# A change to a kernel

A Trainium2 kernel in raw Bass. Each change is traced through the code before it is run; then its result is given, and at the end why.

## The inputs

From the reference program:

~~~python
D_MODEL = 1024
BATCH = 1
SEQ = 256
DEPTH = 2
N_MIXERS = 4
EPS = 1e-6
Q_BLOCK = 128
CHUNK = 128
MLA_HEADS = 8
MLA_NOPE = 128
MLA_ROPE = 64
MLA_V = 128
MLA_Q_LORA = 384
MLA_KV_LORA = 256
ROPE_THETA = 10000.0
DIFF_HEADS = 8
DIFF_HD = D_MODEL // (2 * DIFF_HEADS)
MLSTM_HEADS = 8
MLSTM_QK = D_MODEL // 2 // MLSTM_HEADS
MLSTM_V = D_MODEL // MLSTM_HEADS
RET_HEADS = D_MODEL // 256
RET_QK = 256
RET_V = 2 * D_MODEL // RET_HEADS
FFN_HIDDEN = 2816
CONV_W = 3
DEPTH_2 = 1
ATT_HEADS = 8
ATT_HEAD_DIM = 128
ATT_WIDTH = ATT_HEADS * ATT_HEAD_DIM
MOBA_BLOCK = 256
MOBA_TOPK = 3
Q_CHUNK = 128
ROPE_THETA_2 = 500000.0
ROPE_DIM = ATT_HEAD_DIM // 4
GDN_HEADS = 8
GDN_KDIM = 128
GDN_VDIM = 128
GDN_KWIDTH = GDN_HEADS * GDN_KDIM
GDN_VWIDTH = GDN_HEADS * GDN_VDIM
CONV_WIDTH = 4
GDN_CHUNK = 64
NEG = -1e30
IN_COLS = int(sum(IN_SPLITS))
IN_OFFSETS = [int(o) for o in np.cumsum(IN_SPLITS)[:-1]]
_drawn_inputs = setup_inputs
def setup_inputs(seed=0):
    out = dict(first_inputs(seed))
    for name, value in second_inputs(seed + 1).items():
        if name != "x":
            out[name + "_2"] = value
    return out
def setup_inputs(seed=0):
    import zlib
    import numpy as np
    out = dict(_drawn_inputs(seed))
    spreads = {}
    factors = {'ffn_conv_b': 3.934, 'diff_subln_g': 4.383, 'gdn_norm_w_2': 3.041, 'post_norm_w_2': 2.798}
    for name, (base, spread) in spreads.items():
        noise = np.random.default_rng([zlib.crc32(name.encode()), seed]).standard_normal(out[name].shape)
        drawn = base * np.exp(spread * noise) if base else spread * noise
        out[name] = __import__('jax').numpy.asarray(drawn.astype(out[name].dtype))
    for name, factor in factors.items():
        out[name] = (out[name] * factor).astype(out[name].dtype)
    return out
~~~

## The kernel

This version passes the check below. Parts that the changes do not touch are left out, as marked.

~~~python
from contextlib import ExitStack
import math
import numpy as np
import concourse.bass as bass
from concourse import mybir
F32 = mybir.dt.float32
F32R = mybir.dt.float32r
ALU = mybir.AluOpType
ACT = mybir.ActivationFunctionType
AX = mybir.AxisListType
P = 128
TOK = 256
NT = TOK // P
D = 1024
KB = D // P
EPS = 1e-6
HEADS = 8
FFN = 2816
FFN_STEPS = FFN // (2 * P)
PAIRS = HEADS // 2
MLA_QL, MLA_KVL, MLA_ROPE, MLA_NOPE = 384, 256, 64, 128
MLA_QB, MLA_KVB = MLA_QL // P, MLA_KVL // P
MLA_SCALE = (MLA_NOPE + MLA_ROPE) ** -0.5
MLA_DOWN = MLA_QL + MLA_KVL + MLA_ROPE
DIFF_SCALE = 64 ** -0.5
LAM_INIT = 0.8 - 0.6 * math.exp(-0.3)
ATT_SCALE = P ** -0.5
# ... lines 28 to 30 left out
    def __init__(self, name, widths, count, gpsimd_low=(), lagging=()):
        self.name, self.widths, self.count, self.gpsimd_low, self.lagging = name, widths, count, gpsimd_low, lagging
        self.base = {}
def phases():
    every = {k: 1024 for k in range(6)}
    four = {k: 1024 for k in range(4)}
    ph = dict(
        down_a=Phase("down_a", {k: MLA_DOWN for k in range(6)}, 1),
        down_b=Phase("down_b", {k: MLA_DOWN for k in range(2)}, 1),
        mla=Phase("mla", {0: MLA_QB * 256, 1: MLA_KVB * 256, 2: 1024}, HEADS, lagging=(2,)),
        ffn0=Phase("ffn0", every, FFN_STEPS, (3,), (5,)),
        diff=Phase("diff", {k: 1024 for k in (2, 0, 1, 3)}, HEADS, (1, 3), (3,)),
        ffn1=Phase("ffn1", every, FFN_STEPS, (3,), (5,)),
# ... lines 44 to 49 left out
    used = dict.fromkeys(range(6), 0)
# ... lines 51 to 57 left out
    ph["att"].after, ph["out"].after = [ph["out"]], []
    return ph
# ... lines 60 to 67 stand in the diff
NVEC = sum(w for _, w in VEC.values())
FIRST_VEC = VEC["conv"][0]
# ... lines 70 to 72 left out
for _n, _w in (("ident", P), ("upper", P), ("strict_lower", P), ("level1", P), ("level1_t", P),
               ("levels", LEVELS * P), ("ones", P), ("causal", 3 * P), ("dist", NT * TOK),
               ("mla_cos", NT * MLA_ROPE), ("mla_sin", NT * MLA_ROPE), ("mla_rot", TOK),
               ("att_cos", NT * 2 * ROT), ("att_sin", NT * 2 * ROT)):
    _const(_n, _w)
NCONST = sum(w for _, w in CONST.values())
def constants():
    c = np.zeros((P, NCONST), np.float32)
    def put(name, a):
        o, w = CONST[name]
        c[:, o:o + w] = np.asarray(a, np.float32).reshape(P, w)
# ... lines 84 to 112 left out
def lay_out(a):
# ... lines 114 to 116 left out
    def put(name, x):
        o, w = VEC[name]
        v[:, o:o + w] = np.asarray(x).reshape(P, w)
# ... lines 120 to 127 stand in the diff
    put("gdn_gain", channels(f["gdn_norm_w_2"][0]))
    put("conv", f["conv_w_2"][0].reshape(4, 3, HEADS, P).transpose(3, 2, 1, 0))
    taps = np.concatenate([f["ffn_conv_w"], f["ffn_conv_b"][:, None]], 1)
    put("ffn_conv", taps.reshape(2, 4, 2, FFN_STEPS, 2, P).transpose(5, 0, 3, 4, 2, 1))
    slopes = 2.0 ** (-8.0 * np.arange(1, HEADS + 1) / HEADS)
    put("slope", np.broadcast_to(-slopes / DIFF_SCALE, (P, HEADS)))
    put("dt", np.broadcast_to(np.repeat(f["dt_bias_2"][0], 2), (P, 16)))
# ... lines 135 to 145 stand in the diff
    down = np.concatenate([f["mla_w_dq"][0], f["mla_w_dkv"][0]], 1).reshape(KB, P, MLA_DOWN)
    chunks("down_a", {k: down[k:k + 1] for k in range(6)})
    chunks("down_b", {k: down[6 + k:7 + k] for k in range(2)})
    def rows(w):
# ... lines 150 to 156 left out
    for layer in range(2):
        up = f["ffn_w_up"][layer].reshape(KB, P, 2, FFN_STEPS, 2, P)
# ... lines 159 to 178 left out
def build(nc, dram, y_out):
    ph = phases()
    ctx = ExitStack()
    scope = [ctx]
    def sb(name, shape, dt=F32):
        return scope[-1].enter_context(nc.sbuf_tensor(name, shape, dt))
# ... lines 185 to 188 left out
    def sem(name):
        return ctx.enter_context(nc.semaphore(name))
    def sems(prefix, names):
        return {n: sem(f"{prefix}_{n}") for n in names.split()}
    raw = [sb(f"raw{k}", [P, 1024]) for k in range(5)]
    high = [sb(f"high{k}", [P, 1024], F32R) for k in range(5)]
    low = [sb(f"low{k}", [P, 1024], F32R) for k in range(5)]
# ... lines 196 to 209 stand in the diff
    open_scope()
    raw.append(sb("raw5", [P, 1024]))
# ... lines 212 to 218 stand in the diff
    def vcol(name, at=0, width=None):
        o, w = VEC[name]
        if isinstance(at, int):
# ... lines 222 to 227 stand in the diff
        return ap.unsqueeze(1).to_broadcast([P, n, ap.shape[1]])
    landed = [sem(f"landed{k}") for k in range(6)]
    high_done = [sem(f"high_done{k}") for k in range(6)]
    low_done = [sem(f"low_done{k}") for k in range(6)]
    used = [sem(f"used{k}") for k in range(6)]
    def load(sp, p, k, i):
        n, w = p.base[k] + i, p.widths[k]
        src = dram[f"w_{p.name}_{k}"]
        if not (isinstance(n, int) and n == 0):
            sp.wait_ge(low_done[k], n)
        at = slice(i * P, (i + 1) * P) if isinstance(i, int) else bass.ds(i * P, P)
# ... lines 239 to 251 left out
    def refill(split, p, k, i):
        if not (isinstance(i, int) and i == p.count - 1):
            return split(p, k, i + 1)
        for q in p.after:
            if k in q.widths:
                return split(q, k, 0)
# ... lines 258 to 264 left out
    def lo_of(eng, is_gpsimd=False):
        return lambda p, k, i: split_low(eng, is_gpsimd, p, k, i)
    def chunk_ready(pe, p, k, i):
        pe.wait_ge(low_done[k], p.base[k] + i + 1)
    def mm3(pe, out, lhs, rhs, start, stop):
        pe.matmul(out, lhs[0], rhs[0], start=start, stop=False)
        pe.matmul(out, lhs[0], rhs[1], start=False, stop=False)
        return pe.matmul(out, lhs[1], rhs[0], start=False, stop=stop)
    def both(h, l, *at):
# ... lines 274 to 296 stand in the diff
        def __call__(self, ins):
            ins.then_inc(self.s, 1)
            self.k += 1
            assert self.k <= self.per
            self.eng.wait_ge(self.s, self.at + self.k)
    def over(eng, count, body, peel_end=1):
        body(0)
        with eng.Fori(1, count - peel_end) as i:
            body(eng.snap(i))
# ... lines 306 to 315 stand in the diff
                act.wait_ge(*turned(bank))
            if p >= banks:
                act.wait_ge(s["xl"], base + p - banks + 1)
            act.activation(h, src, ACT.Copy, scale=gain).then_inc(s["xh"], 1)
    def evac_split_dve(dve, items, base, s):
# ... lines 321 to 393 stand in the diff
        sp.dma_start(vec[:, 0:FIRST_VEC], dram["vec"][:, 0:FIRST_VEC]).then_inc(g["tables"], 16)
    def start_later_sp(sp):
# ... lines 396 to 401 stand in the diff
    ckh, ckl = sb("ckh", [P, MLA_KVB, TOK], F32R), sb("ckl", [P, MLA_KVB, TOK], F32R)
    rope_pad = sb("rope_pad", [P, NT, P])
# ... lines 404 to 409 left out
    oh, ol = sb("oh", [P, TOK], F32R), sb("ol", [P, TOK], F32R)
    def down_pe(pe):
        for b in range(KB):
# ... lines 413 to 419 stand in the diff
                last = mm3(pe, acc[:, 2 + t, 0:320], x, wslot(k, MLA_QL, MLA_DOWN), b == 0, b == KB - 1)
            last.then_inc(used[k], 1)
        pe.wait_ge(m["cn"], 4)
        pe.wait_ge(m["rope_k"], 3)
        for src, bank, half in ((0, 0, 0), (1, 0, 1), (2, 1, 0), (3, 1, 1), (4, 2, 0), (5, 2, 1)):
# ... lines 425 to 427 left out
            if half:
                last.then_inc(m["turned"], 1)
    latent = sb("latent", [P, NT, 5 * P])
    def latent_items():
        def item(src, bank, half):
            h, l, gain = ((cqh, cql, vcol("q_gain", src, 1)) if src < 3 else (ckh, ckl, vcol("kv_gain", src - 3, 1)))
# ... lines 434 to 436 left out
    def down_act(act):
        split = hi_of(act)
# ... lines 439 to 443 left out
        for t in range(NT):
            act.activation(hn[:, t, MLA_QL:MLA_QL + MLA_KVL], acc[:, 2 + t, 0:MLA_KVL], ACT.Square,
                           accum_out=stat[:, 6 + t:7 + t]).then_inc(m["sq"], 1)
# ... lines 447 to 459 left out
    def down_dve(dve):
        split = lo_of(dve)
# ... lines 462 to 464 left out
        dve.tensor_tensor(mean[:, 4:8], stat[:, 4:8], vcol("norm_scale", 0, 4), ALU.mult).then_inc(m["mean"], 1)
        dve.wait_ge(m["mean"], 1)
        dve.tensor_scalar(mean[:, 4:8], mean[:, 4:8], EPS, None, ALU.add).then_inc(m["mean"], 1)
# ... lines 468 to 472 left out
        dve.tensor_tensor(rope_pad[:, :, MLA_ROPE:P], rope_a[:], rope_b[:], ALU.add).then_inc(m["rope_k"], 1)
        dve.wait_ge(m["root"], 1)
        for t in range(NT):
            dve.tensor_scalar(latent[:, t, 0:MLA_QL], acc[:, t, 0:MLA_QL], stat[:, 12 + t:13 + t], None, ALU.mult).then_inc(m["cn"], 1)
            dve.tensor_scalar(latent[:, t, MLA_QL:5 * P], acc[:, 2 + t, 0:MLA_KVL], stat[:, 14 + t:15 + t], None,
                              ALU.mult).then_inc(m["cn"], 1)
        for k in range(2):
            refill(split, ph["down_b"], k, 0)
        evac_split_dve(dve, latent_items(), 0, m)
        first_of_next(split, ph["down_b"])
    def down_pool(pool):
        pool.wait_ge(m["mean"], 2)
        pool.tensor_tensor(stat[:, 12:16], mean[:, 4:8], power[:, 0:4], ALU.pow).then_inc(m["root"], 1)
    def mla_pe(pe):
        def queries_keys(j):
            chunk_ready(pe, ph["mla"], 0, j)
            chunk_ready(pe, ph["mla"], 1, j)
            if isinstance(j, int) and j == 0:
                pe.wait_ge(m["xl"], 5)
# ... lines 492 to 495 left out
            project_t(pe, W[0][:, TOK:2 * TOK], 1, 256, 0, (ckh, ckl), MLA_KVB).then_inc(m["qk"], 1)
# ... lines 497 to 541 left out
        with pe.Fori(2, HEADS - 1) as r:
            head(pe.snap(r))
# ... lines 544 to 550 stand in the diff
            act.wait_ge(m["qk"], j + 1)
            act.activation(q_sb[:], W[0][:, 0:TOK], ACT.Copy)
            act.activation(k_sb[:], W[0][:, TOK:2 * TOK], ACT.Copy).then_inc(h["qkev"], 1)
        def head(i):
# ... lines 555 to 557 left out
            for t in range(NT):
                last = act.activation(prob[:, t, :], W[2][:, t * TOK:(t + 1) * TOK], ACT.Exp, bias=soft[:, 4 + t:5 + t],
                                      scale=MLA_SCALE, accum_out=soft[:, 8 + t:9 + t])
# ... lines 561 to 577 left out
        split = lo_of(dve)
# ... lines 579 to 605 left out
            dve.tensor_tensor(ol[:], W[3][:, 0:TOK], oh[:], ALU.subtract).then_inc(h["ol"], 1)
# ... lines 607 to 614 left out
    hh = [sb(f"hh{j}", [P, TOK], F32R) for j in range(2)]
    hl = [sb(f"hl{j}", [P, TOK], F32R) for j in range(2)]
    def ffn_pe(pe, layer):
        p = (ph["ffn0"], ph["ffn1"])[layer]
        done = layer * FFN_STEPS
        def up(j, i):
            for gate, bank in ((1, 2 * j), (0, 2 * j + 1)):
                chunk_ready(pe, p, bank, i)
                if not (isinstance(i, int) and i + done == 0):
                    pe.wait_ge(f[j]["g_tap"] if gate else f[j]["v_tap"], 2 * (i + done))
                first = isinstance(i, int) and i == 0 and j == 0 and gate
                project_t(pe, W[bank][:, 0:TOK], bank, arriving=2 * layer + 1 if first else None).then_inc(used[bank], 1)
        def down(j, i, start=False, stop=False):
            chunk_ready(pe, p, 4 + j, i)
            pe.wait_ge(f[j]["hl"], i + done + 1)
            rows_out(pe, 4 + j, hh[j], hl[j], start, stop).then_inc(used[4 + j], 1)
        def step(i):
            up(0, i)
            if not (isinstance(i, int) and i == 0):
# ... lines 634 to 641 stand in the diff
    def ffn_act(act, layer):
        p = (ph["ffn0"], ph["ffn1"])[layer]
        done = layer * FFN_STEPS
        split = hi_of(act)
        def block(j, i, between):
            late = j == 1 and isinstance(i, int) and i == FFN_STEPS - 1
            for value in range(2):
                bank, s = 2 * j + value, f[j]
                act.wait_ge(used[bank], p.base[bank] + i + 1)
                if value and not (isinstance(i, int) and i + done == 0):
                    act.wait_ge(s["h32"], i + done)
                act.activation((cg, cv)[value][j][:], W[bank][:, 0:TOK], ACT.Identity,
                               scale=ffn_taps(layer, i, j, value, 1, 0),
                               bias=ffn_taps(layer, i, j, value, 3, 0)).then_inc((s["g_mid"], s["v_mid"])[value], 1)
                if not late:
                    refill(split, p, bank, i)
            act.wait_ge(f[j]["g_tap"], 2 * (i + done) + 2)
            act.activation(gelu[j][:], cg[j][:], ACT.Gelu_apprx_tanh).then_inc(f[j]["gelu"], 1)
            act.wait_ge(f[j]["h32"], i + done + 1)
            if not (isinstance(i, int) and i + done == 0):
                act.wait_ge(used[4 + j], used_before(i, j))
            act.activation(hh[j][:], h32[j][:], ACT.Copy).then_inc(f[j]["hh"], 1)
            if late:
                for bank in (2 * j, 2 * j + 1):
                    refill(split, p, bank, i)
            between()
        def used_before(i, j):
            return p.base[4 + j] + i
# ... lines 670 to 677 stand in the diff
        p = (ph["ffn0"], ph["ffn1"])[layer]
        done = layer * FFN_STEPS
        split = lo_of(dve)
        def block(j, i):
            last_step = isinstance(i, int) and i == FFN_STEPS - 1
            for value in range(2):
                bank, s = 2 * j + value, f[j]
                mid, tap, c = (s["g_mid"], s["v_mid"])[value], (s["g_tap"], s["v_tap"])[value], (cg, cv)[value][j]
                dve.wait_ge(mid, i + done + 1)
                dve.scalar_tensor_tensor(c[:, 1:TOK], W[bank][:, 0:TOK - 1], ffn_taps(layer, i, j, value, 0, 0),
                                         c[:, 1:TOK], ALU.mult, ALU.add).then_inc(tap, 1)
                dve.wait_ge(tap, 2 * (i + done) + 1)
                dve.scalar_tensor_tensor(c[:, 0:TOK - 1], W[bank][:, 1:TOK], ffn_taps(layer, i, j, value, 2, 0),
                                         c[:, 0:TOK - 1], ALU.mult, ALU.add).then_inc(tap, 1)
                if not (j and last_step):
                    refill(split, p, bank, i)
# ... lines 694 to 703 stand in the diff
            refill(split, p, 4, i)
        over(dve, FFN_STEPS, step)
        refill(split, p, 5, FFN_STEPS - 1)
    def ffn_pool(pool, layer):
        p = (ph["ffn0"], ph["ffn1"])[layer]
        done = layer * FFN_STEPS
        split = lo_of(pool, True)
        def hidden(j, i):
            s = f[j]
            pool.wait_ge(s["gelu"], i + done + 1)
            pool.wait_ge(s["v_tap"], 2 * (i + done) + 2)
# ... lines 715 to 718 left out
            pool.tensor_tensor(hl[j][:], h32[j][:], hh[j][:], ALU.subtract).then_inc(s["hl"], 1)
        def step(i):
            hidden(0, i)
            if not (isinstance(i, int) and i == 0):
                refill(split, p, 5, i - 1)
            refill(split, p, 0, i)
            refill(split, p, 1, i)
            hidden(1, i)
            refill(split, p, 2, i)
            refill(split, p, 3, i)
            refill(split, p, 4, i)
            if isinstance(i, int) and i == FFN_STEPS - 1:
                first_of_next(split, p)
# ... lines 732 to 743 left out
        dve.tensor_scalar(sub[:], vcol("sub_gain"), 1.0 - LAM_INIT, None, ALU.mult)
# ... lines 745 to 755 left out
    def diff_pe(pe):
# ... lines 757 to 770 left out
        def turn_result(i):
            pe.wait_ge(d["on"], i + 1)
            for t in range(NT):
                last = pe.transpose(W[3][:, t * P:(t + 1) * P], onorm[:, t, :], ident)
            last.then_inc(d["ot"], 1)
# ... lines 776 to 783 stand in the diff
            pe.wait_ge(h["qkev"], i + 1 + DIFF_SEEN)
# ... lines 785 to 827 left out
        split = hi_of(act)
# ... lines 829 to 876 left out
        split = lo_of(dve)
# ... lines 878 to 894 left out
            dve.scalar_tensor_tensor(ol[:], W[3][:, 0:TOK], sub[:], oh[:], ALU.mult, ALU.subtract).then_inc(h["ol"], 1)
# ... lines 896 to 942 left out
        split = lo_of(pool, True)
        def result_root(i):
            pool.wait_ge(d["ms"], i + 1)
            pool.tensor_tensor(stat[:, 12:14], mean[:, 4:6], power[:, 0:2], ALU.pow).then_inc(d["root"], 1)
# ... lines 947 to 964 left out
    z_ = sems("z", "pe act dve")
# ... lines 966 to 969 left out
    gdn_gain = sb("gdn_gain", [P, 1])
    obh, obl = sb("obh", [P, HEADS, TOK], F32R), sb("obl", [P, HEADS, TOK], F32R)
# ... lines 972 to 978 stand in the diff
                last = mm3(pe, W[0][:, t * 16:(t + 1) * 16], (xh[:, b, t * P:(t + 1) * P], xl[:, b, t * P:(t + 1) * P]),
                           wslot(4, b * 16, (b + 1) * 16), b == 0, b == KB - 1)
        last.then_inc(used[4], 1)
# ... lines 982 to 988 left out
    def gates_act(act):
        act.wait_ge(z_["dve"], 1)
        act.activation(gate["th"][:], W[0][:, 0:32].rearrange("p (t x) -> p x t", t=NT)[:, 0:8, :], ACT.Tanh,
                       scale=0.5).then_inc(z_["act"], 1)
# ... lines 993 to 1014 left out
        dve.scalar_tensor_tensor(gate["sp"][:], gate["z"][:], 0.0, gate["ln"][:], ALU.max, ALU.add).then_inc(z_["dve"], 1)
# ... lines 1016 to 1020 left out
        dve.tensor_scalar(gdn_gain[:], vcol("gdn_gain"), 0.5, None, ALU.mult).then_inc(z_["dve"], 1)
# ... lines 1022 to 1030 left out
    e_ = sems("e", "turned turned_v sums cums tv grown sq mean root tk back backev dd exp lu be kk mk mt mtev init_g bm init_v "
              "xm tt x t f1 f1ev f2 f2ev f3 f3ev f4 osq oss om oroot on ot o32 oh ol chain")
    tanh_ = [sb(f"tanh{x}", [P, TOK]) for x in range(4)]
    open_scope()
    conv = [sb(f"conv{x}", [P, TOK]) for x in range(3)]
# ... lines 1036 to 1039 left out
    mean8, root8, fac8 = sb("mean8", [P, 8]), sb("root8", [P, 8]), sb("fac8", [P, 8])
    sq = sb("sq", [P, 8, P])
# ... lines 1042 to 1177 left out
    def gate_at(name, j, step=1, chunk=None):
# ... lines 1179 to 1188 left out
        dve.tensor_scalar(mean8[:], ssq[:], 0.25, EPS, ALU.mult, ALU.add).then_inc(e_["mean"], 1)
# ... lines 1190 to 1221 left out
    def init_dve(dve, j):
        dve.wait_ge(e_["mtev"], j + 1)
        chain = Chain(dve, e_["init_v"], 2, j)
        chain(dve.tensor_tensor(bm[:, 1, :, :], mt[:], repeat(cst("level1_t"), 4), ALU.mult))
# ... lines 1226 to 1232 stand in the diff
            pool.wait_ge(e_["mk"], j)
        for e in range(2):
            pool.tensor_tensor(mask_e[:, e, 1, :, :], dec_u[:, 2 * e:2 * e + 2, :], repeat(cst("upper"), NT), ALU.mult)
        last = pool.tensor_tensor(dec_l[:], dec_l[:], repeat(cst("strict_lower"), 4), ALU.mult)
# ... lines 1237 to 1370 left out
        split = hi_of(act)
# ... lines 1372 to 1402 left out
        split = hi_of(act)
# ... lines 1404 to 1462 left out
        split = lo_of(pool, True)
# ... lines 1464 to 1481 left out
        pool.tensor_tensor(obl[:, pair, :], og32[:], obh[:, pair, :], ALU.subtract).then_inc(e_["ol"], 1)
    def gdn_pool(pool):
        split = lo_of(pool, True)
# ... lines 1485 to 1574 left out
        split = hi_of(act)
# ... lines 1576 to 1625 left out
        split = lo_of(dve)
# ... lines 1627 to 1681 left out
    def att_pool(pool):
        split = lo_of(pool, True)
        def head(i):
# ... lines 1685 to 1691 left out
            at = slice(i, i + 1) if isinstance(i, int) else bass.ds(i, 1)
# ... lines 1693 to 1705 left out
    mgh, mgl = sb("mgh", [P, TOK], F32R), sb("mgl", [P, TOK], F32R)
    def out_pe(pe):
# ... lines 1708 to 1714 stand in the diff
                chunk_ready(pe, ph["out"], k, i)
                if not is0(i):
                    pe.wait_ge(freed[0], i + freed[1])
                project_t(pe, W[k][:, 0:TOK], k, x=x).then_inc(used[k], 1)
                if k == 1 and not is0(i):
                    add_output(i - 1, start=isinstance(i, int) and i == 1)
        pe.wait_ge(h["ol"], HEADS + ATT_SEEN)
        pe.wait_ge(t_["zs"], HEADS)
        pe.wait_ge(e_["ol"], PAIRS)
# ... lines 1724 to 1729 left out
        split = hi_of(act)
# ... lines 1731 to 1747 left out
        split = lo_of(dve)
# ... lines 1749 to 1766 left out
    def out_pool(pool):
        split = lo_of(pool, True)
        def group(i):
# ... lines 1770 to 1772 left out
                refill(split, ph["out"], 4, i - 1)
# ... lines 1774 to 1781 stand in the diff
        start_sp(sp)
# ... lines 1783 to 1792 left out
        def load_loop(p):
# ... lines 1794 to 1804 left out
            with sp.Fori(2, p.count) as r:
                i = sp.snap(r)
                order = [*prompt, *p.lagging] if late else [*prompt[:2], *p.lagging, *prompt[2:]]
# ... lines 1808 to 1829 left out
        for p in ph.values():
            if p.name == "gdn":
                load_pairs(p, ph["gdnz"])
# ... lines 1833 to 1841 stand in the diff
        pre_pe(pe, 0)
# ... lines 1843 to 1857 left out
    def _(act):
# ... lines 1859 to 1861 left out
        act.wait_ge(g["tables"], 32)
        pre_act_split(act, 0)
        for k in range(2, 6):
# ... lines 1865 to 1890 stand in the diff
        out_act(act)
# ... lines 1892 to 1928 stand in the diff
        out_dve(dve)
        post_dve(dve, 4, ph["out"], 4)
# ... lines 1931 to 1957 stand in the diff
    import concourse.bacc as bacc
# ... lines 1959 to 1961 left out
    dram = {n[3:]: nc.dram_tensor(n, a.shape, F32, kind="ExternalInput").ap() for n, a in arrays.items()}
# ... lines 1963 to 1966 left out
~~~

## The check

Each version is built for the chip and then run in the instruction-level simulator with its race detector on. The run must end, and the outputs must be finite and agree with the reference within bounds. A version can fail by a data race, a semaphore race, a deadlock, NaN or inf, wrong values, a read of memory that it has not written, or a refusal by the build. The simulator fills memory that was never written with NaN and refuses most reads of bytes that still belong to an earlier tile.

## Change 1, to the kernel above

~~~diff
--- before.py
+++ after.py
@@ -60,8 +60,8 @@
 VEC = {}
 def _vec(name, width):
     VEC[name] = (sum(w for _, w in VEC.values()), width)
-for _n, _w in (("pre_gain", 5 * KB), ("q_gain", MLA_QB), ("kv_gain", MLA_KVB), ("sub_gain", 1),
-               ("gdn_gain", 1), ("norm_scale", 8), ("conv", HEADS * 12), ("ffn_conv", 2 * FFN_STEPS * 16),
+for _n, _w in (("q_gain", MLA_QB), ("kv_gain", MLA_KVB), ("sub_gain", 1),
+               ("gdn_gain", 1), ("norm_scale", 8), ("power", 8), ("conv", HEADS * 12), ("ffn_conv", 2 * FFN_STEPS * 16),
                ("slope", HEADS), ("dt", 2 * HEADS), ("a_log", 2 * HEADS), ("lam", 256),
                ("l2_factor", 8)):
     _vec(_n, _w)
@@ -120,8 +120,6 @@
     def channels(x):
         return x.reshape(-1, P).T
     ng = f["norm_g"]
-    put("pre_gain", np.concatenate([channels(g) for g in (ng[0, 0], ng[0, 2], ng[1, 0], ng[1, 2],
-                                                          f["pre_norm_w_2"][0])], 1))
     put("q_gain", channels(f["mla_q_norm_g"][0]))
     put("kv_gain", channels(f["mla_kv_norm_g"][0]))
     put("sub_gain", channels(f["diff_subln_g"][0]))
@@ -135,11 +133,14 @@
     put("a_log", np.broadcast_to(np.repeat(f["a_log_2"][0], 2), (P, 16)))
     put("lam", np.broadcast_to(f["diff_lambda"][0].reshape(-1), (P, 256)))
     put("norm_scale", np.broadcast_to(np.array([1 / MLA_QL, 1 / MLA_QL, 1 / MLA_KVL, 1 / MLA_KVL, 0, 0, 0, 0]), (P, 8)))
+    put("power", np.full((P, 8), -0.5))
     fac = np.array([0.5 * P ** -0.5, 0.5 * P ** -0.5, 0.5, 0.5] * 2)
     put("l2_factor", np.broadcast_to(fac, (P, 8)))
     out["vec"] = v
-    out["post_gain"] = np.ascontiguousarray(np.broadcast_to(
-        np.stack([ng[0, 1], ng[0, 3], ng[1, 1], ng[1, 3], f["post_norm_w_2"][0]])[:, None], (5, P, D)))
+    post = np.stack([ng[0, 1], ng[0, 3], ng[1, 1], ng[1, 3], f["post_norm_w_2"][0]])
+    pre = np.stack([ng[0, 0], ng[0, 2], ng[1, 0], ng[1, 2], f["pre_norm_w_2"][0]])
+    out["post_gain"] = np.ascontiguousarray(np.broadcast_to(post[:, None], (5, P, D)))
+    out["pre_gain"] = np.ascontiguousarray(np.broadcast_to(pre[:, None], (5, P, D)))
     def chunks(name, parts):
         for slot, x in parts.items():
             out[f"w_{name}_{slot}"] = np.ascontiguousarray(x).reshape(x.shape[0] * P, -1)
@@ -196,14 +197,14 @@
     const = sb("const", [P, NCONST])
     vec = sb("vec", [P, NVEC])
     post_gain = sb("post_gain_sb", [P, D])
+    pre_gain = sb("pre_gain_sb", [P, D])
     hid = sb("hid", [P, NT, D])
     hn = sb("hn", [P, NT, D])
     junk = sb("junk", [P, 512])
     xh = sb("xh", [P, KB, TOK], F32R)
     xl = sb("xl", [P, KB, TOK], F32R)
-    stat = sb("stat", [P, 16])
+    stat = sb("stat", [P, 24])
     mean = sb("mean", [P, 16])
-    power = sb("power", [P, 8])
     v_sb = sb("v_sb", [P, NT, P])
     soft = sb("soft", [P, 16])
     o32 = sb("o32", [P, TOK])
@@ -212,7 +213,8 @@
     high.append(sb("high5", [P, 1024], F32R))
     low.append(sb("low5", [P, 1024], F32R))
     acc = ctx.enter_context(nc.psum_tensor("acc", [P, 4, 512], F32))
-    W = [ctx.enter_context(nc.psum_tensor(f"work{k}", [P, 512], F32)) for k in range(4)]
+    work = ctx.enter_context(nc.psum_tensor("work", [P, 4, 512], F32))
+    W = [work[:, k, :] for k in range(4)]
     def cst(name, shape=None, **dims):
         o, w = CONST[name]
         return const[:, o:o + w] if shape is None else const[:, o:o + w].rearrange(shape, **dims)
@@ -222,6 +224,7 @@
             return vec[:, o + at:o + at + (width or w)]
         return vec[:, bass.ds(at + o, width)]
     ident = cst("ident")
+    power = vcol("power")
     def spread(ap, n):
         return ap.unsqueeze(2).to_broadcast([P, ap.shape[1], n])
     def repeat(ap, n):
@@ -274,23 +277,27 @@
         return h[at], l[at]
     def wslot(k, a, b):
         return high[k][:, a:b], low[k][:, a:b]
-    SPLIT_ORDER = [0, 2, 4, 6, 1, 3, 5, 7]
     def project_t(pe, out, k, width=P, offset=0, x=None, blocks=KB, arriving=None):
         x = x or (xh, xl)
-        order = range(blocks) if arriving is None else SPLIT_ORDER
-        for n, b in enumerate(order):
-            if arriving is not None:
-                pe.wait_ge(n_["xl"], KB * arriving + max(n + 1, 5))
+        for b in range(blocks):
+            if arriving is not None and b % 4 == 0:
+                pe.wait_ge(n_["xl"], 4 * arriving + 2 + b // 2)
             o = b * width + offset
-            last = mm3(pe, out, wslot(k, o, o + P), (x[0][:, b, :], x[1][:, b, :]), n == 0, n == blocks - 1)
+            last = mm3(pe, out, wslot(k, o, o + P), (x[0][:, b, :], x[1][:, b, :]), b == 0, b == blocks - 1)
+        return last
+    def rows_of_tile(pe, t, k, oh, ol, start, stop):
+        for half in range(2):
+            c = half * 512
+            last = mm3(pe, acc[:, 2 * t + half, :], (oh[:, t * P:(t + 1) * P], ol[:, t * P:(t + 1) * P]),
+                       wslot(k, c, c + 512), start, stop)
         return last
     def rows_out(pe, k, oh, ol, start, stop):
         for t in range(NT):
-            for half in range(2):
-                c = half * 512
-                last = mm3(pe, acc[:, 2 * t + half, :], (oh[:, t * P:(t + 1) * P], ol[:, t * P:(t + 1) * P]),
-                           wslot(k, c, c + 512), start, stop)
+            last = rows_of_tile(pe, t, k, oh, ol, start, stop)
         return last
+    def rows_out_end(pe, k, oh, ol):
+        rows_of_tile(pe, 0, k, oh, ol, False, True).then_inc(q_["acc"], 1)
+        rows_of_tile(pe, 1, k, oh, ol, False, True).then_inc(used[k], 1)
     class Chain:
         def __init__(self, eng, s, per, i, seen=0):
             self.eng, self.s, self.per, self.at, self.k = eng, s, per, i * per + seen, 0
@@ -306,10 +313,10 @@
         for i in range(count - peel_end, count):
             body(i)
     g = sems("g", "x tables const")
-    n_ = sems("n", "hid sq mean root hn turned xh xl")
+    n_ = sems("n", "hid sq mean root hn turned xh xl gain")
     h = sems("h", "qkev s mx sm e p pt ptev vev pv oh ol rope roped turned turned_ev")
     DIFF_SEEN, ATT_SEEN = HEADS, 2 * HEADS
-    q_ = sems("q", "sq mean root upd gain")
+    q_ = sems("q", "acc sq mean root upd gain")
     def evac_split_act(act, items, banks, base, s, turned=None):
         for p, (src, gain, h, l, bank) in enumerate(items):
             if turned:
@@ -321,73 +328,128 @@
         for p, (src, gain, h, l, bank) in enumerate(items):
             dve.wait_ge(s["xh"], base + p + 1)
             dve.scalar_tensor_tensor(l, src, gain, h, ALU.mult, ALU.subtract).then_inc(s["xl"], 1)
-    def x_items(n):
-        out = []
-        for p in range(KB):
-            b = SPLIT_ORDER[p]
-            out.append((W[b // 2][:, (b % 2) * TOK:(b % 2 + 1) * TOK], vcol("pre_gain", n * KB + b, 1),
-                        xh[:, b, :], xl[:, b, :], b // 2))
-        return out
+    def turned(t, half):
+        return work[:, 2 * t + half, :].rearrange("p (b k) -> p b k", k=P)
+    def x_part(x, t, half):
+        return x[:, 4 * half:4 * half + 4, t * P:(t + 1) * P]
     def pre_pe(pe, n):
         for t in range(NT):
-            pe.wait_ge(n_["hn"], 2 * n + t + 1)
-            for b in range(KB):
-                last = pe.transpose(W[b // 2][:, (b % 2) * TOK + t * P:(b % 2) * TOK + (t + 1) * P],
-                                    hn[:, t, b * P:(b + 1) * P], ident)
-                if b % 2 and t == NT - 1:
-                    last.then_inc(n_["turned"], 1)
+            for half in range(2):
+                pe.wait_ge(n_["hn"], 4 * n + 2 * t + half + 1)
+                for b in range(4):
+                    at = (4 * half + b) * P
+                    last = pe.transpose(work[:, 2 * t + half, b * P:(b + 1) * P], hn[:, t, at:at + P], ident)
+                last.then_inc(n_["turned"], 1)
+    def cols(half):
+        return slice(512 * half, 512 * half + 512)
+    def pre_square(act, n, t):
+        for half in range(2):
+            if n:
+                act.wait_ge(n_["hid"], 4 * (n - 1) + 2 * t + half + 1)
+            elif half == 0:
+                act.wait_ge(g["x"], 16)
+            c = cols(half)
+            act.activation(hn[:, t, c], hid[:, t, c], ACT.Square, scale=1 / 32,
+                           accum_out=stat[:, 16 + 2 * t + half:17 + 2 * t + half]).then_inc(n_["sq"], 1)
+    def pre_split_act(act, n, t):
+        for half in range(2):
+            act.wait_ge(n_["turned"], 4 * n + 2 * t + half + 1)
+            act.activation(x_part(xh, t, half), turned(t, half), ACT.Copy).then_inc(n_["xh"], 1)
+    def pre_mean(dve, n, t):
+        dve.wait_ge(n_["sq"], 4 * n + 2 * t + 2)
+        dve.tensor_scalar(mean[:, t:t + 1], stat[:, 16 + 2 * t:17 + 2 * t], stat[:, 17 + 2 * t:18 + 2 * t], EPS,
+                          ALU.add, ALU.add).then_inc(n_["mean"], 1)
+    def pre_norm(dve, n, t, half):
+        dve.wait_ge(n_["root"], 2 * n + t + 1)
+        if t == 0 and half == 0:
+            dve.wait_ge(n_["gain"], 16 * (n + 1))
+        c = cols(half)
+        dve.scalar_tensor_tensor(hn[:, t, c], hid[:, t, c], stat[:, 8 + t:9 + t], pre_gain[:, c], ALU.mult,
+                                 ALU.mult).then_inc(n_["hn"], 1)
+    def pre_split_dve(dve, n):
+        for half in range(2):
+            for t in range(NT):
+                dve.wait_ge(n_["xh"], 4 * n + 2 * t + half + 1)
+                dve.tensor_tensor(x_part(xl, t, half), turned(t, half), x_part(xh, t, half),
+                                  ALU.subtract).then_inc(n_["xl"], 1)
+    def pre_pool(pool, n, t):
+        pool.wait_ge(n_["mean"], 2 * n + t + 1)
+        pool.tensor_tensor(stat[:, 8 + t:9 + t], mean[:, t:t + 1], power[:, 0:1], ALU.pow).then_inc(n_["root"], 1)
+    def acc_ready(eng, n, t, p, k):
+        if t == 0:
+            eng.wait_ge(q_["acc"], n + 1)
+        else:
+            eng.wait_ge(used[k], p.base[k] + p.count)
+    def post_square(act, n, t, p, k):
+        acc_ready(act, n, t, p, k)
+        for half in (0, 1):
+            if half == 1:
+                act.wait_ge(q_["upd"], 4 * n + 2 * t + 1)
+            at = 4 * t + 2 * half
+            act.activation(xh[:, at:at + 2, :].rearrange("p b k -> p (b k)"), acc[:, 2 * t + half, :], ACT.Square, scale=1 / 32,
+                           accum_out=stat[:, 20 + 2 * t + half:21 + 2 * t + half]).then_inc(q_["sq"], 1)
+    def post_gained(dve, n, t, p, k):
+        acc_ready(dve, n, t, p, k)
+        if t == 0:
+            dve.wait_ge(q_["gain"], 16 * (n + 1))
+        for half in (1, 0):
+            if half == 0:
+                dve.wait_ge(q_["sq"], 4 * n + 2 * t + 1)
+            dve.tensor_tensor(hn[:, t, cols(half)], acc[:, 2 * t + half, :], post_gain[:, cols(half)],
+                              ALU.mult).then_inc(q_["upd"], 1)
+    def post_mean(dve, n, t):
+        dve.wait_ge(q_["sq"], 4 * n + 2 * t + 2)
+        dve.tensor_scalar(mean[:, 2 + t:3 + t], stat[:, 20 + 2 * t:21 + 2 * t], stat[:, 21 + 2 * t:22 + 2 * t], EPS,
+                          ALU.add, ALU.add).then_inc(q_["mean"], 1)
+    def post_add(dve, n, t):
+        dve.wait_ge(q_["upd"], 4 * n + 2 * t + 2)
+        dve.wait_ge(q_["root"], 2 * n + t + 1)
+        for half in range(2):
+            c = cols(half)
+            dve.scalar_tensor_tensor(hid[:, t, c], hn[:, t, c], stat[:, 10 + t:11 + t], hid[:, t, c], ALU.mult,
+                                     ALU.add).then_inc(n_["hid"], 1)
+    def post_pool(pool, n, t):
+        pool.wait_ge(q_["mean"], 2 * n + t + 1)
+        pool.tensor_tensor(stat[:, 10 + t:11 + t], mean[:, 2 + t:3 + t], power[:, 0:1], ALU.pow).then_inc(q_["root"], 1)
+    def post_act(act, n, p, k):
+        for t in range(NT):
+            post_square(act, n, t, p, k)
+    def post_dve(dve, n, p, k):
+        for t in range(NT):
+            post_gained(dve, n, t, p, k)
+            post_mean(dve, n, t)
+            post_add(dve, n, t)
     def pre_act(act, n):
         for t in range(NT):
-            if n:
-                act.wait_ge(n_["hid"], 2 * (n - 1) + t + 1)
-            elif t == 0:
-                act.wait_ge(g["x"], 16)
-            act.activation(hn[:, t, :], hid[:, t, :], ACT.Square, accum_out=stat[:, t:t + 1]).then_inc(n_["sq"], 1)
+            pre_square(act, n, t)
     def pre_act_split(act, n):
-        evac_split_act(act, x_items(n), 4, KB * n, n_, lambda bank: (n_["turned"], 4 * n + bank + 1))
+        for t in range(NT):
+            pre_split_act(act, n, t)
     def pre_dve(dve, n):
+        pre_mean(dve, n, 0)
+        pre_norm(dve, n, 0, 0)
+        pre_mean(dve, n, 1)
+        pre_norm(dve, n, 0, 1)
+        for half in range(2):
+            pre_norm(dve, n, 1, half)
+    def boundary_act(act, n, p, k):
+        post_act(act, n, p, k)
+        pre_act(act, n + 1)
+        pre_act_split(act, n + 1)
+    def boundary_dve(dve, n, p, k):
+        post_dve(dve, n, p, k)
+        pre_dve(dve, n + 1)
+        pre_split_dve(dve, n + 1)
+    def boundary_pool(pool, n):
         for t in range(NT):
-            dve.wait_ge(n_["sq"], 2 * n + t + 1)
-            dve.tensor_scalar(mean[:, t:t + 1], stat[:, t:t + 1], 1.0 / D, EPS, ALU.mult, ALU.add).then_inc(n_["mean"], 1)
-            dve.wait_ge(n_["root"], 2 * n + t + 1)
-            dve.tensor_scalar(hn[:, t, :], hid[:, t, :], stat[:, 8 + t:9 + t], None, ALU.mult).then_inc(n_["hn"], 1)
-    def pre_dve_split(dve, n):
-        evac_split_dve(dve, x_items(n), KB * n, n_)
-    def pre_pool(pool, n):
+            post_pool(pool, n, t)
         for t in range(NT):
-            pool.wait_ge(n_["mean"], 2 * n + t + 1)
-            pool.tensor_tensor(stat[:, 8 + t:9 + t], mean[:, t:t + 1], power[:, 0:1], ALU.pow).then_inc(n_["root"], 1)
-    def post_act(act, n, p, k):
-        act.wait_ge(used[k], p.base[k] + p.count)
-        for t in range(NT):
-            if t:
-                act.wait_ge(q_["upd"], 2 * n + 1)
-            act.activation(xh[:, 4 * t:4 * t + 4, :].rearrange("p b k -> p (b k)"),
-                           acc[:, 2 * t:2 * t + 2, :].rearrange("p a b -> p (a b)"), ACT.Square,
-                           accum_out=stat[:, 2 + t:3 + t]).then_inc(q_["sq"], 1)
-    def post_dve(dve, n, p, k):
-        dve.wait_ge(q_["gain"], 16 * (n + 1))
-        dve.wait_ge(used[k], p.base[k] + p.count)
-        for t in (1, 0):
-            if t == 0:
-                dve.wait_ge(q_["sq"], 2 * n + 1)
-                dve.tensor_scalar(mean[:, 2:3], stat[:, 2:3], 1.0 / D, EPS, ALU.mult, ALU.add).then_inc(q_["mean"], 1)
-            dve.tensor_tensor(hn[:, t, :], acc[:, 2 * t:2 * t + 2, :].rearrange("p a b -> p (a b)"), post_gain[:],
-                              ALU.mult).then_inc(q_["upd"], 1)
-        dve.wait_ge(q_["sq"], 2 * n + 2)
-        dve.tensor_scalar(mean[:, 3:4], stat[:, 3:4], 1.0 / D, EPS, ALU.mult, ALU.add).then_inc(q_["mean"], 1)
-        dve.wait_ge(q_["upd"], 2 * n + 2)
-        for t in range(NT):
-            dve.wait_ge(q_["root"], 2 * n + t + 1)
-            dve.scalar_tensor_tensor(hid[:, t, :], hn[:, t, :], stat[:, 10 + t:11 + t], hid[:, t, :], ALU.mult,
-                                     ALU.add).then_inc(n_["hid"], 1)
-    def post_pool(pool, n):
-        for t in range(NT):
-            pool.wait_ge(q_["mean"], 2 * n + t + 1)
-            pool.tensor_tensor(stat[:, 10 + t:11 + t], mean[:, 2 + t:3 + t], power[:, 0:1], ALU.pow).then_inc(q_["root"], 1)
-        if n < 4:
-            pool.wait_ge(q_["upd"], 2 * n + 2)
-            pool.dma_start(post_gain[:], dram["post_gain"][n + 1]).then_inc(q_["gain"], 16)
+            pre_pool(pool, n + 1, t)
+        pool.wait_ge(q_["upd"], 4 * n + 4)
+        pool.dma_start(post_gain[:], dram["post_gain"][n + 1]).then_inc(q_["gain"], 16)
+        if n < 3:
+            pool.wait_ge(n_["hn"], 4 * n + 8)
+            pool.dma_start(pre_gain[:], dram["pre_gain"][n + 2]).then_inc(n_["gain"], 16)
     def start_sp(sp):
         sp.dma_start(hid[:], dram["x"].rearrange("(t p) d -> p t d", p=P)).then_inc(g["x"], 16)
         sp.dma_start(const[:, 0:P], dram["const"][:, 0:P]).then_inc(g["tables"], 16)
@@ -396,6 +458,7 @@
         sp.dma_start(const[:, P:NCONST], dram["const"][:, P:NCONST]).then_inc(g["const"], 16)
         sp.dma_start(vec[:, FIRST_VEC:NVEC], dram["vec"][:, FIRST_VEC:NVEC]).then_inc(g["const"], 16)
     def start_pool(pool):
+        pool.dma_start(pre_gain[:], dram["pre_gain"][0]).then_inc(n_["gain"], 16)
         pool.dma_start(post_gain[:], dram["post_gain"][0]).then_inc(q_["gain"], 16)
     m = sems("m", "sq mean root cn turned xh xl krev rope_k qk")
     cqh, cql = sb("cqh", [P, MLA_QB, TOK], F32R), sb("cql", [P, MLA_QB, TOK], F32R)
@@ -413,7 +476,7 @@
             p, k = (ph["down_a"], b) if b < 6 else (ph["down_b"], b - 6)
             chunk_ready(pe, p, k, 0)
             if b == 0:
-                pe.wait_ge(n_["xl"], KB)
+                pe.wait_ge(n_["xl"], 4)
             for t in range(NT):
                 x = (xh[:, b, t * P:(t + 1) * P], xl[:, b, t * P:(t + 1) * P])
                 mm3(pe, acc[:, t, 0:MLA_QL], x, wslot(k, 0, MLA_QL), b == 0, b == KB - 1)
@@ -544,7 +607,7 @@
         head(HEADS - 1)
         chunk_ready(pe, ph["mla"], 2, HEADS - 1)
         pe.wait_ge(h["ol"], HEADS)
-        rows_out(pe, 2, oh, ol, False, True).then_inc(used[2], 1)
+        rows_out_end(pe, 2, oh, ol)
     def mla_act(act):
         split = hi_of(act)
         def take_qk(j):
@@ -634,8 +697,23 @@
                 down(1, i - 1)
             up(1, i)
             down(0, i, start=isinstance(i, int) and i == 0)
-        over(pe, FFN_STEPS, step)
-        down(1, FFN_STEPS - 1, stop=True)
+        step(0)
+        with pe.Fori(1, FFN_STEPS - 1) as r:
+            step(pe.snap(r))
+        last = FFN_STEPS - 1
+        up(0, last)
+        up(1, last)
+        down(1, last - 1)
+        for t in range(NT):
+            for j in range(2):
+                if t == 0:
+                    chunk_ready(pe, p, 4 + j, last)
+                    pe.wait_ge(f[j]["hl"], last + done + 1)
+                rows = rows_of_tile(pe, t, 4 + j, hh[j], hl[j], False, j == 1)
+                if t == 0 and j == 1:
+                    rows.then_inc(q_["acc"], 1)
+                if t == 1:
+                    rows.then_inc(used[4 + j], 1)
     def ffn_taps(layer, i, j, value, tap, lo_, hi_=None):
         at = layer * FFN_STEPS * 16 + (2 * j + value) * 4 + tap
         return vcol("ffn_conv", i * 16 + at, 1)
@@ -670,8 +748,11 @@
         def step(i):
             if isinstance(i, int) and i == FFN_STEPS - 1:
                 first_of_next(split, p)
-            block(0, i, lambda: None if isinstance(i, int) and i == 0 else refill(split, p, 5, i - 1))
-            block(1, i, lambda: refill(split, p, 4, i))
+            end = isinstance(i, int) and i == FFN_STEPS - 1
+            block(0, i, lambda: None if end or isinstance(i, int) and i == 0 else refill(split, p, 5, i - 1))
+            block(1, i, lambda: refill(split, p, 5, i - 1) if end else refill(split, p, 4, i))
+            if end:
+                refill(split, p, 4, i)
         over(act, FFN_STEPS, step)
         refill(split, p, 5, FFN_STEPS - 1)
     def ffn_dve(dve, layer):
@@ -694,10 +775,11 @@
         def step(i):
             last_step = isinstance(i, int) and i == FFN_STEPS - 1
             block(0, i)
-            if not (isinstance(i, int) and i == 0):
+            if not last_step and not (isinstance(i, int) and i == 0):
                 refill(split, p, 5, i - 1)
             block(1, i)
             if last_step:
+                refill(split, p, 5, i - 1)
                 for bank in (2, 3):
                     refill(split, p, bank, i)
                 first_of_next(split, p)
@@ -776,8 +858,10 @@
         def add_output(i):
             chunk_ready(pe, ph["diff"], 3, i)
             pe.wait_ge(h["ol"], i + 1 + DIFF_SEEN)
-            int_ = isinstance(i, int)
-            rows_out(pe, 3, oh, ol, int_ and i == 0, int_ and i == HEADS - 1).then_inc(used[3], 1)
+            if isinstance(i, int) and i == HEADS - 1:
+                rows_out_end(pe, 3, oh, ol)
+            else:
+                rows_out(pe, 3, oh, ol, isinstance(i, int) and i == 0, False).then_inc(used[3], 1)
         def head(i):
             first = isinstance(i, int) and i == 0
             more = not (isinstance(i, int) and i == HEADS - 1)
@@ -972,7 +1056,7 @@
     def flat(t):
         return t[:].rearrange("p h t -> p (h t)")
     def gates_pe(pe):
-        pe.wait_ge(n_["xl"], KB * 5)
+        pe.wait_ge(n_["xl"], 4 * 5)
         chunk_ready(pe, ph["gates"], 4, 0)
         for t in range(NT):
             for b in range(KB):
@@ -1226,7 +1310,7 @@
         chain(dve.tensor_tensor(inv[:, 1, :, :], repeat(ident, 4), bm[:, 1, :, :], ALU.subtract))
     def root_pool(pool, j):
         pool.wait_ge(e_["mean"], j + 1)
-        pool.tensor_tensor(root8[:], mean8[:], power[:], ALU.pow).then_inc(e_["root"], 1)
+        pool.tensor_tensor(root8[:], mean8[:], power, ALU.pow).then_inc(e_["root"], 1)
     def mask_pool(pool, j):
         pool.wait_ge(e_["exp"], j + 1)
         if not is0(j):
@@ -1708,7 +1792,10 @@
         def add_output(i, start=False, stop=False):
             chunk_ready(pe, ph["out"], 4, i)
             pe.wait_ge(r_["ml"], i + 1 + DVE_SEEN)
-            rows_out(pe, 4, mgh, mgl, start, stop).then_inc(used[4], 1)
+            if stop:
+                rows_out_end(pe, 4, mgh, mgl)
+            else:
+                rows_out(pe, 4, mgh, mgl, start, stop).then_inc(used[4], 1)
         def group(i):
             for k, x, freed in ((0, (xh, xl), (r_["tha"], ACT_SEEN)), (1, (xh, xl), (r_["thb"], ACT_SEEN)),
                                 (2, (oah, oal), (r_["ma"], DVE_SEEN)), (3, (obh, obl), (r_["mb"], DVE_SEEN))):
@@ -1774,8 +1861,6 @@
             refill(split, ph["out"], 2, i)
             refill(split, ph["out"], 3, i)
         over(pool, HEADS, group)
-    stored = sem("stored")
-    ready = sems("s", "power")
     block = ctx.enter_context(nc.Block())
     @block.sync
     def _(sp):
@@ -1833,9 +1918,10 @@
             elif p.name != "gdnz":
                 load_loop(p)
         for t in range(NT):
-            sp.wait_ge(n_["hid"], 8 + t + 1)
-            sp.dma_start(y_out[t * P:(t + 1) * P, :], hid[:, t, :]).then_inc(stored, 16)
-        sp.wait_ge(stored, 16 * NT)
+            for half in range(2):
+                sp.wait_ge(n_["hid"], 16 + 2 * t + half + 1)
+                sp.dma_start(y_out[t * P:(t + 1) * P, cols(half)], hid[:, t, cols(half)]).then_inc(g["x"], 16)
+        sp.wait_ge(g["x"], 16 + 16 * NT * 2)
     @block.tensor
     def _(pe):
         pe.wait_ge(g["tables"], 32)
@@ -1865,26 +1951,18 @@
             split_high(act, ph["down_a"], k, 0)
         down_act(act)
         mla_act(act)
-        post_act(act, 0, ph["mla"], 2)
-        pre_act(act, 1)
-        pre_act_split(act, 1)
+        boundary_act(act, 0, ph["mla"], 2)
         first_of_next(hi_of(act), ph["mla"])
         refill(hi_of(act), ph["mla"], 2, HEADS - 1)
         act.wait_ge(g["const"], 32)
         ffn_act(act, 0)
-        post_act(act, 1, ph["ffn0"], 5)
-        pre_act(act, 2)
-        pre_act_split(act, 2)
+        boundary_act(act, 1, ph["ffn0"], 5)
         diff_setup_act(act)
         diff_act(act)
-        post_act(act, 2, ph["diff"], 3)
-        pre_act(act, 3)
-        pre_act_split(act, 3)
+        boundary_act(act, 2, ph["diff"], 3)
         refill(hi_of(act), ph["diff"], 3, HEADS - 1)
         ffn_act(act, 1)
-        post_act(act, 3, ph["ffn1"], 5)
-        pre_act(act, 4)
-        pre_act_split(act, 4)
+        boundary_act(act, 3, ph["ffn1"], 5)
         gates_act(act)
         gdn_act(act)
         att_act(act)
@@ -1892,37 +1970,28 @@
         post_act(act, 4, ph["out"], 4)
     @block.vector
     def _(dve):
-        dve.memset(power[:], -0.5).then_inc(ready["power"], 1)
         dve.wait_ge(g["x"], 16)
         pre_dve(dve, 0)
         for k in range(2):
             split_low(dve, False, ph["down_a"], k, 0)
         dve.wait_ge(g["tables"], 32)
-        pre_dve_split(dve, 0)
+        pre_split_dve(dve, 0)
         for k in range(2, 6):
             split_low(dve, False, ph["down_a"], k, 0)
         dve.wait_ge(g["const"], 32)
         down_dve(dve)
         mla_dve(dve)
-        post_dve(dve, 0, ph["mla"], 2)
-        pre_dve(dve, 1)
-        pre_dve_split(dve, 1)
+        boundary_dve(dve, 0, ph["mla"], 2)
         first_of_next(lo_of(dve), ph["mla"])
         refill(lo_of(dve), ph["mla"], 2, HEADS - 1)
         ffn_dve(dve, 0)
-        post_dve(dve, 1, ph["ffn0"], 5)
-        pre_dve(dve, 2)
-        pre_dve_split(dve, 2)
+        boundary_dve(dve, 1, ph["ffn0"], 5)
         diff_setup_dve(dve)
         diff_dve(dve)
-        post_dve(dve, 2, ph["diff"], 3)
-        pre_dve(dve, 3)
-        pre_dve_split(dve, 3)
+        boundary_dve(dve, 2, ph["diff"], 3)
         refill(lo_of(dve), ph["diff"], 3, HEADS - 1)
         ffn_dve(dve, 1)
-        post_dve(dve, 3, ph["ffn1"], 5)
-        pre_dve(dve, 4)
-        pre_dve_split(dve, 4)
+        boundary_dve(dve, 3, ph["ffn1"], 5)
         gates_dve(dve)
         gdn_dve(dve)
         att_dve(dve)
@@ -1931,27 +2000,25 @@
     @block.gpsimd
     def _(pool):
         start_pool(pool)
-        pool.wait_ge(ready["power"], 1)
-        pre_pool(pool, 0)
+        pool.wait_ge(g["tables"], 32)
+        for t in range(NT):
+            pre_pool(pool, 0, t)
         down_pool(pool)
-        post_pool(pool, 0)
-        pre_pool(pool, 1)
+        boundary_pool(pool, 0)
         first_of_next(lo_of(pool, True), ph["mla"])
         ffn_pool(pool, 0)
-        post_pool(pool, 1)
-        pre_pool(pool, 2)
+        boundary_pool(pool, 1)
         diff_pool(pool)
-        post_pool(pool, 2)
-        pre_pool(pool, 3)
+        boundary_pool(pool, 2)
         refill(lo_of(pool, True), ph["diff"], 3, HEADS - 1)
         ffn_pool(pool, 1)
-        post_pool(pool, 3)
-        pre_pool(pool, 4)
+        boundary_pool(pool, 3)
         pool.wait_ge(g["const"], 32)
         gdn_pool(pool)
         att_pool(pool)
         out_pool(pool)
-        post_pool(pool, 4)
+        for t in range(NT):
+            post_pool(pool, 4, t)
     close_scope()
     ctx.close()
 def kernel(**inputs):
~~~

### Trace

**Step 1. The hunks in order.**
- VEC: drops `pre_gain` (40 columns), adds `power` (8) before `conv`.
- lay_out: fills `power` with -0.5 and emits `out["pre_gain"]` as (5, P, D) next to `post_gain`.
- Buffers: adds `pre_gain` [P, 1024], widens `stat` to 24, drops the SBUF `power`; four work tensors become one `work` [P, 4, 512] with views `W`.
- `project_t` takes natural block order and new `xl` waits; `rows_of_tile` and `rows_out_end` appear.
- Semaphores: adds `n_["gain"]` and `q_["acc"]`.
- Norms: pre and post helpers are rewritten per tile and half, with `boundary_*` wrappers.
- `start_pool` gains a DMA of `pre_gain`.
- `down_pe`, mla end, `ffn_pe` tail, ffn act/dve refill order, diff end, `gates_pe`, `root_pool` and out end are adapted.
- SP: stores are per half on `g["x"]`. Act, vector and gpsimd blocks call the boundaries; the power memset and its wait go.

**Step 2. `power`.** Who writes it before pool reads it? VEC widths before it are 3 + 2 + 1 + 1 + 8 = 15, so it is columns 15 to 22 and `FIRST_VEC` is 23. `vec[:, 0:FIRST_VEC]` increments `g["tables"]` by 16, as does the identity, and pool runs `pool.wait_ge(g["tables"], 32)` before `pre_pool`. Requiring both increments in full satisfies the DMA warning about shared semaphores. The removed memset took `ready["power"]` and its only printed wait with it.

**Step 3. PSUM views.** `acc` takes four banks and `work` four, eight in all. `W[k]` is exactly bank k. Each transpose writes `work[:, 2 * t + half, b * P:(b + 1) * P]`, and `turned(t, half)` reads the same bank as four groups of 128. Those land in blocks 4·half to 4·half+3 at tokens of tile t, which is what `x_part` names.

**Step 4. First pre norm, n=0.**
- Act waits x 16, squares the halves and raises `sq` to 4; the 1/32 scale gives the division by 1024.
- DVE waits `sq` 2, writes `mean[:, 0:1]` and raises `mean` to 1.
- Pool waits mean 1, writes `stat[:, 8:9]` and raises `root` to 1.
- DVE waits root 1 and `gain` 16. `start_pool` issued `pre_gain[0]`, so 16 arrives.
- DVE overwrites `hn` only after `sq` 2 for tile 0 and `sq` 4 for tile 1, so the square's output is finished.
- `hn` reaches 4 in the order (0,0), (0,1), (1,0), (1,1); PE waits 1, 2, 3, 4 and `turned` reaches 4.

Act copies four parts, raising `xh` to 4. DVE waits 1, 3, 2, 4 and raises `xl` to 4, meeting `pe.wait_ge(n_["xl"], 4)` in `down_pe`. This part runs.

**Step 5. Post norm, n=0.** Can PE and a reader share a bank? `rows_out_end` finishes tile 0 in banks 0 and 1, raises `q_["acc"]` to 1, then writes banks 2 and 3 and raises `used[2]`. PE matmuls complete in program order according to the Trainium skill's page "TensorE: Matmul & The Clock Gate", so both signals cover all earlier PE reads of `xh`.

Inside a tile, act squares bank 2t while DVE multiplies bank 2t+1. Act then waits `upd` 2t+1 and DVE waits `sq` 2t+1, and they swap. That respects the bank × quadrant collision rule of the skill's "PSUM — Partial Sum Buffer". Post gain waits 16, loaded by `start_pool`. `post_add` waits `upd` 2 and root 1 for tile 0, `upd` 4 and root 2 for tile 1, leaving `n_["hid"]` at 4.

**Step 6. Second pre norm, n=1: who supplies its gain?** Act waits `hid` 1, 2, 3, 4 and raises `sq` to 6, then 8. `pre_mean(dve, 1, 0)` waits 6 and raises `mean` to 3; pool raises root to 3. Next comes `pre_norm(dve, 1, 0, 0)`: it waits root 3, then `dve.wait_ge(n_["gain"], 16 * (n + 1))`, which is 32.

The increments of `n_["gain"]` are:
- `start_pool`: `dram["pre_gain"][0]`, giving 16.
- `boundary_pool(pool, n)` for n < 3: `dram["pre_gain"][n + 2]`, so rows 2, 3 and 4.

Row 1 has no load. Could the row 2 load at n=0 at least raise the count to 32? It sits behind `pool.wait_ge(n_["hn"], 4 * n + 8)`, which is 8. After pre norm 0 `hn` stands at 4, and its next increment is the one in `pre_norm(dve, 1, 0, 0)`. DVE waits for pool's DMA and pool waits for DVE's norms.

**Step 7. Could another line load row 1?** `n_["gain"]` and the SBUF tensor `pre_gain` are new names, so an unchanged left-out line cannot raise or fill them. Every changed line is in the diff. `down_pool` is printed whole, and the gpsimd block goes directly from it to `boundary_pool(pool, 0)`. `start_later_sp` loads only const and vec. Nothing else increments the semaphore.

Does pool reach the wait without another obstacle? It does `post_pool` for two tiles, then `pre_pool(pool, 1, 0)` with mean 3 and `pre_pool(pool, 1, 1)` with mean 4. DVE raises mean to 4 only after `pre_norm(dve, 1, 0, 0)`, so pool already stops at `pre_pool(pool, 1, 1)`. That corrects the pool position in step 6; the cycle still has no exit, since the only further gain DMA is later on that same pool queue.

**Step 8. Remaining places.**
- `project_t` with arriving=1 waits `xl` 6 at b=0 and 8 at b=4. DVE raises the lower half's two tiles first, so the counts agree.
- The `ffn_pe` tail runs tile 0 for j = 0, 1 with both `hl` waits, raises `acc`, then runs tile 1 and raises `used[4]` and `used[5]`; only the last product has stop.
- `post_gain` rows 1 to 4 are loaded behind `upd` 4n+4, five rows in total with row 0. Here the count fits the waits, unlike `pre_gain`.
- Stores wait `hid` 17 to 20, and the final wait is 16 + 64 = 80 on `g["x"]`. The early waits for 16 are ordered before those stores through the norm chain.
- SBUF grows by about 3.8 KiB per partition. The full total cannot be formed from the printed lines.
- `scalar_tensor_tensor` on `hid` and `pre_gain` reads two SBUF inputs, both from partition 0, so they share a quadrant.

**Step 9. Weighing.** The semaphore counts up to the end of mla agree, and no race was found before the first boundary. At that boundary DVE needs gain 32 while only 16 can ever arrive, on every schedule. A space refusal or an unseen race earlier is merely possible. The forecast is a hang in the pre norm of layer part 1: DVE stuck on `n_["gain"]`, pool on `n_["mean"]`, PE on `n_["hn"]` and act on `n_["turned"]`.

Verdict before the run: it deadlocks (chance of passing: 2 in 100).

### Result

The version deadlocked.

~~~text
DeadlockException: Deadlock detected!
simulate(): machine quiescent with 54 timeline(s) still parked — deadlock:
  core 0 I-129: parked on SemWait { wait: SyncWait { sync_type: semaphore, id: 114, ant_name: Some("low_done2"), wait_mode: sem_ge_imm, wait_value: Some(10), wait_reg: None }, receive_overhead_ns: 0 }
  core 0 I-4404: parked on SemWait { wait: SyncWait { sync_type: semaphore, id: 132, ant_name: Some("n_turned"), wait_mode: sem_ge_imm, wait_value: Some(5), wait_reg: None }, receive_overhead_ns: 8 }
  core 0 I-5836: parked on SemWait { wait: SyncWait { sync_type: semaphore, id: 135, ant_name: Some("n_gain"), wait_mode: sem_ge_imm, wait_value: Some(32), wait_reg: None }, receive_overhead_ns: 7 }
[cut]
~~~

## Trying a fix

Steps 6 and 7 found this fault. The message parks one wait on n_gain at 32, the second norm's gain, and one on n_turned at 5, which needs that norm. The repair must load pre_gain row 1 once hn reaches 4; the message is cut.

~~~diff
--- before.py
+++ after.py
@@ -2004,4 +2004,6 @@
         for t in range(NT):
             pre_pool(pool, 0, t)
+        pool.wait_ge(n_["hn"], 4)
+        pool.dma_start(pre_gain[:], dram["pre_gain"][1]).then_inc(n_["gain"], 16)
         down_pool(pool)
         boundary_pool(pool, 0)
~~~

The wait for hn 4 puts the load after all four reads of row 0 and after the wait for gain 16, so neither bytes nor count race. Gain then reaches 32 before the first boundary, and rows 2 to 4 bring 48, 64 and 80 for the later norms. Pool needs nothing from down_pool to pass the wait, so no new cycle forms. The remaining risk is a fault in later phases that the hang hid; the printed counts there agree. Chance of passing: 90 in 100.

The patched version passed the check.

The run confirms that every wait is met and that the outputs pass with row 1 loaded; the patched version was not run on a chip. The patch cures the fault and keeps the whole change. Pool now holds `down_pool` back until norm 0 ends, but its wait for `m["mean"]` at 2 is met only by `down_dve`, which stands after norm 0 on the DVE queue. The load, with its wait, could also stand at the end of `down_pool`.

## Why change 1 failed

The rule comes from the code: a wait for a count is met only if increments that do not themselves depend on the waiting work add up to it. Each reload of `pre_gain` must also bring the row that the next norm uses, so raising the count alone would not be a cure. Before the change these gains sat in `vec`, which was loaded once, with no reload and no count per norm. A chip would hang too (not run): the Trainium skill's page "Debugging Trainium Hangs" names unsatisfiable semaphore waits as a usual cause.

The trace in hindsight. The forecast was right. Step 6 decided it by listing every increment of `n_["gain"]` against the wait for 32, and step 7 correctly moved pool's stop to `pre_pool(pool, 1, 1)`.

Step 8 is false in "only the last product has stop". `rows_of_tile(pe, t, 4 + j, hh[j], hl[j], False, j == 1)` closes each tile and half, so four products, one per `acc` bank, have stop. This does not touch the verdict.

Step 9's claim that the counts agree up to the end of mla rests partly on left-out lines. The result shows DVE reaching the norm-1 wait, which settles the doubt about a build refusal for space; the patched version keeps the same buffers.

To carry over. When a constant table becomes a buffer reloaded by DMA, list which row each load brings and sum the increments against every use's wait, including the first reuse. Check also that no load sits on a queue behind work that needs the use which the load serves.
